# A change to a kernel

A Trainium2 kernel in Tile. Each change is traced through the code before it is run; then its result is given, and at the end why.

## The inputs

From the reference program:

~~~python
D_MODEL = 1024
BATCH = 1
SEQ = 512
DEPTH = 2
CTX_LEN = 256
GRID_W = 64
A_WIDTH = 512
A_GROUPS = 4
CHUNK = 128
B_HEADS = 8
B_QK_DIM = 64
B_V_DIM = 2 * B_QK_DIM
B_WIDTH = B_HEADS * B_V_DIM
QK_COLS = 2 * B_HEADS * B_QK_DIM
Q_BLOCK = 128
ROPE_THETA = 10000.0
C_WIDTH = 512
CONV_W = 3
N_BRANCH = 3
D_FF = 2816
EPS = 1e-6
A_U = 0
A_V = A_U + A_WIDTH
B_Q = A_V + A_WIDTH
B_K = B_Q + QK_COLS
B_V = B_K + QK_COLS
C_IN = B_V + B_WIDTH
GATE = C_IN + 3 * C_WIDTH
IN_COLS = GATE + N_BRANCH * D_MODEL
kernel_name = 'hybrid_sgu_diffattn_shortconv_dit'
_drawn_inputs = setup_inputs
def setup_inputs(seed: int = 0) -> dict:
    key = jax.random.key(seed)
    ks = jax.random.split(key, 32)
    D = D_MODEL
    def nrm(k, shape, scale):
        return jax.random.normal(k, shape, jnp.float32) * scale
    return {
        'x': nrm(ks[0], (BATCH, SEQ, D), 1.0),
        'c': nrm(ks[1], (BATCH, D), 1.0),
        'ctx': nrm(ks[2], (BATCH, CTX_LEN, D), 1.0),
        'c_ctx': nrm(ks[3], (D,), 1.0),
        'ada_w': nrm(ks[4], (DEPTH, D, 6 * D), 0.5 * D ** -0.5),
        'ada_b': nrm(ks[5], (DEPTH, 6 * D), 0.02),
        'norm1_g': 1.0 + nrm(ks[6], (DEPTH, D), 0.02),
        'norm2_g': 1.0 + nrm(ks[7], (DEPTH, D), 0.02),
        'w_in': nrm(ks[8], (DEPTH, D, IN_COLS), D ** -0.5),
        'sgu_ln_g': 1.0 + nrm(ks[9], (DEPTH, A_WIDTH), 0.02),
        'sgu_w': nrm(ks[10], (DEPTH, A_GROUPS, CHUNK, CHUNK), CHUNK ** -0.5),
        'sgu_b': 1.0 + nrm(ks[11], (DEPTH, A_GROUPS, CHUNK), 0.02),
        'q_norm_g': 1.0 + nrm(ks[12], (DEPTH, B_QK_DIM), 0.02),
        'k_norm_g': 1.0 + nrm(ks[13], (DEPTH, B_QK_DIM), 0.02),
        'lam_q1': nrm(ks[14], (DEPTH, B_QK_DIM), 0.1),
        'lam_k1': nrm(ks[15], (DEPTH, B_QK_DIM), 0.1),
        'lam_q2': nrm(ks[16], (DEPTH, B_QK_DIM), 0.1),
        'lam_k2': nrm(ks[17], (DEPTH, B_QK_DIM), 0.1),
        'subln_g': 1.0 + nrm(ks[18], (DEPTH, B_V_DIM), 0.02),
        'conv_w': nrm(ks[19], (DEPTH, CONV_W, C_WIDTH), CONV_W ** -0.5),
        'w_br_a': nrm(ks[20], (DEPTH, A_WIDTH, D), A_WIDTH ** -0.5),
        'w_br_b': nrm(ks[21], (DEPTH, B_WIDTH, D), B_WIDTH ** -0.5),
        'w_br_c': nrm(ks[22], (DEPTH, C_WIDTH, D), C_WIDTH ** -0.5),
        'w_out': nrm(ks[23], (DEPTH, D, D), D ** -0.5),
        'ffn_up': nrm(ks[24], (DEPTH, D, 2 * D_FF), D ** -0.5),
        'ffn_conv_w': nrm(ks[25], (DEPTH, CONV_W, 2 * D_FF), CONV_W ** -0.5),
        'ffn_conv_b': nrm(ks[26], (DEPTH, 2 * D_FF), 0.02),
        'ffn_down': nrm(ks[27], (DEPTH, D_FF, D), D_FF ** -0.5),
    }
def setup_inputs(seed=0):
    import zlib
    import numpy as np
    out = dict(_drawn_inputs(seed))
    spreads = {}
    factors = {'norm1_g': 4.613,
     'norm2_g': 17.838,
     'sgu_ln_g': 50.845,
     'sgu_b': 50.054,
     'q_norm_g': 32.15,
     'k_norm_g': 27.687,
     'lam_q1': 3.558,
     'lam_k1': 11.266,
     'lam_q2': 3.613,
     'lam_k2': 4.852,
     'subln_g': 200.0,
     'ffn_conv_b': 21.031}
    for name, (base, spread) in spreads.items():
        noise = np.random.default_rng([zlib.crc32(name.encode()), seed]).standard_normal(out[name].shape)
        drawn = base * np.exp(spread * noise) if base else spread * noise
        out[name] = __import__('jax').numpy.asarray(drawn.astype(out[name].dtype))
    for name, factor in factors.items():
        out[name] = (out[name] * factor).astype(out[name].dtype)
    return out
~~~

## The kernel

This version passes the check below. Parts that the changes do not touch are left out, as marked.

~~~python
import math
from contextlib import ExitStack
from itertools import islice
import numpy as np
import concourse.bass as bass
import concourse.tile as tile
from concourse import mybir
from concourse.masks import make_identity
F32 = mybir.dt.float32
F32R = mybir.dt.float32r
I32 = mybir.dt.int32
AF = mybir.ActivationFunctionType
ALU = mybir.AluOpType
AX = mybir.AxisListType
PSUM = bass.MemoryType.PSUM
DRAM = bass.MemoryType.DRAM
NL, NC, T, D = 512, 256, 768, 1024
NH, QD, VD = 8, 64, 128
FF = 2816
NFT = FF // 128
EPS = 1e-6
GROUPS = [(0, 8), (8, 16), (16, 22)]
C_U, C_VS, C_Q, C_K, C_V, C_C, C_G = 0, 512, 1024, 2048, 3072, 4096, 5632
PC_ADAB, PC_N1, PC_N2, PC_CW, PC_FW, PC_FB, PC_SUB, PC_LNG = 0, 48, 56, 64, 76, 208, 252, 253
PC_N = 257
RW_QG, RW_KG, RW_QS, RW_KS, RW_LAM, RW_N = 0, 64, 128, 192, 256, 512
N_HALF = 2 * (NH * 3 + 12 + 4 + 4 + 24 + 8 + 8 + 8 + 44 + 24)
N_ADA = 4 * 24
N_LAST = 3
N_VS = 2
def weave(*gens):
    act = [[g, 0.0, float(tot)] for g, tot in gens]
    while act:
        act.sort(key=lambda e: e[1] / e[2])
        e = act[0]
        try:
            e[1] += next(e[0])
        except StopIteration:
            act.remove(e)
class Stream:
    def __init__(self, nc, dram, pool, rbufs, sbufs):
        self.nc, self.dram, self.pool = nc, dram, pool
        self.rbufs, self.sbufs = rbufs, sbufs
        self.lo_eng = nc.vector
        self.keys, self.loaded, self.split = [], 0, 0
        self.raw, self.hl = {}, {}
    def load_to(self, n):
        n = min(n, N_HALF)
        while self.loaded < n:
            i = self.loaded
            t = self.pool.tile([128, 1024], F32, tag="wraw", bufs=self.rbufs, name="wraw")
            self.nc.sync.dma_start(t, self.dram[i])
            self.raw[i] = t
            self.loaded += 1
    def split_to(self, n):
        n = min(n, N_HALF)
        while self.split < n:
            i = self.split
            self.load_to(i + 1)
            raw = self.raw.pop(i)
            hi = self.pool.tile([128, 1024], F32R, tag="whi", bufs=self.sbufs, name="whi")
            lo = self.pool.tile([128, 1024], F32R, tag="wlo", bufs=self.sbufs, name="wlo")
            self.nc.scalar.copy(hi, raw)
            self.lo_eng.tensor_tensor(lo, raw, hi.bitcast(F32), ALU.subtract)
            self.hl[i] = (hi, lo)
            self.split += 1
    def take(self, *key, ahead=1):
        i = len(self.keys)
        self.keys.append(key)
        self.split_to(i + 1 + ahead)
        self.load_to(i + 1 + ahead + self.rbufs)
        return self.hl.pop(i)
    def ahead(self):
        i = len(self.keys) + 2
        self.split_to(i)
        self.load_to(i + self.rbufs)
class Raw:
    def __init__(self, nc, dram, pool, bufs):
        self.nc, self.dram, self.pool, self.bufs, self.limit = nc, dram, pool, bufs, 0
        self.keys, self.loaded, self.raw = [], 0, {}
    def load_to(self, n):
        while self.loaded < min(n, self.limit):
            i = self.loaded
            t = self.pool.tile([128, 1024], F32, tag="araw", bufs=self.bufs, name="araw")
            self.eng.dma_start(t, self.dram[i])
            self.raw[i] = t
            self.loaded += 1
    def start(self, pool, chunks, bufs, eng):
        self.eng = eng
        self.pool, self.bufs = pool, bufs
        self.limit = len(self.keys) + 4 * chunks
        self.load_to(len(self.keys) + min(bufs, 2))
    def take(self, *key):
        i = len(self.keys)
        self.keys.append(key)
        self.load_to(i + 1)
        return self.raw.pop(i)
class Net:
    def __init__(self, tc, d, out):
        self.tc, self.nc, self.d, self.out = tc, tc.nc, d, out
        self.later, self.pre, self.cp = [], {}, {}
        self.np = 0
    def rsqrt(self, pool, v, n, tag):
        y = pool.tile([128, n], F32, tag=tag + "y", bufs=1, name="rsy")
        t = pool.tile([128, n], F32, tag=tag + "t", bufs=1, name="rst")
        nv = pool.tile([128, n], F32, tag=tag + "n", bufs=1, name="rsn")
        self.rsqrt_in(y, v, t, nv)
        return y
    def rsqrt_in(self, y, v, t, nv):
        nc = self.nc
        nc.vector.tensor_scalar(y.bitcast(I32), v.bitcast(I32), 1, None, ALU.logical_shift_right)
        nc.vector.tensor_scalar(y.bitcast(I32), y.bitcast(I32), -1, 0x5F3759DF, ALU.mult, ALU.add)
        nc.vector.tensor_scalar(nv, v, -0.5, None, ALU.mult)
        for _ in range(3):
            nc.vector.tensor_tensor(t, y, y, ALU.mult)
            nc.vector.tensor_tensor(t, t, nv, ALU.mult)
            nc.vector.scalar_tensor_tensor(y, t, 1.5, y, ALU.add, ALU.mult)
    def split(self, hi, lo, x):
        self.nc.scalar.copy(hi, x)
        self.nc.vector.tensor_tensor(lo, x, hi.bitcast(F32), ALU.subtract)
    def gemm(self, w, ks, xs, segs, pss, c0=0, first=True, last=True):
        nc = self.nc
        hi, lo = w
        n = len(ks)
        for i, k in enumerate(ks):
            hh = hi[:, (c0 + k) * 128:(c0 + k + 1) * 128]
            hl = lo[:, (c0 + k) * 128:(c0 + k + 1) * 128]
            xh, xl = xs[k]
            st, sp = first and i == 0, last and i == n - 1
            for (o, m, _), ps in zip(segs, pss):
                nc.tensor.matmul(ps[:, :m], lhsT=hh, rhs=xh[:, o:o + m], start=st, stop=False)
                nc.tensor.matmul(ps[:, :m], lhsT=hh, rhs=xl[:, o:o + m], start=False, stop=False)
            for (o, m, _), ps in zip(segs, pss):
                nc.tensor.matmul(ps[:, :m], lhsT=hl, rhs=xh[:, o:o + m], start=False, stop=sp)
    def fm(self, key, ks=None, xs=None, segs=None, w=None, c0=0, ahead=True):
        segs = segs or self.segs
        w = w or self.ws.take(*key)
        pss = [self.mm.tile([128, 512], F32, tag="mm", name="mm") for _ in segs]
        self.gemm(w, ks or list(range(8)), xs or self.h, segs, pss, c0)
        if ahead:
            self.ws.ahead()
            self.flush()
        return pss
    def flush(self):
        todo, self.later = self.later, []
        for f in todo:
            f()
    def ada_fin(self, cols, l, n):
        for s, c in enumerate(cols):
            self.nc.vector.tensor_tensor(self.mod[l][s][:, 4 * n:4 * n + 4], c,
                                         self.pc[l][:, PC_ADAB + 4 * n:PC_ADAB + 4 * n + 4], ALU.add)
    def ada_pe(self, l, n):
        nc = self.nc
        ps = self.ad.tile([128, 512], F32, tag="ad", name="ad")
# ... lines 155 to 163 left out
        rows = self.small.tile([2, 512], F32, tag="adarow", bufs=1, name="adarow")
        nc.scalar.copy(rows, ps[0:2, :])
        yield 1000
        def fin():
            pt = self.ad.tile([128, 512], F32, tag="ad", name="ad")
            for i in range(4):
                nc.tensor.transpose(pt[:, 2 * i:2 * i + 2], rows[:, i * 128:(i + 1) * 128], self.ident[0:2, 0:2])
            pv = pt[:, 0:8].rearrange("p (i s) -> p s i", s=2)
            self.ada_fin([pv[:, s, :] for s in range(2)], l, n)
        yield fin
    def ada_dve(self, l, n):
        nc = self.nc
        ns = 2 if l == 0 or n < 4 else 1
        acc = [self.ast.pool.tile([128, 512], F32, tag=f"aacc{s}", bufs=2, name="aacc") for s in range(ns)]
# ... lines 178 to 190 left out
        def fin():
            pt = self.ad.tile([128, 512], F32, tag="ad", name="ad")
            for s in range(ns):
                for i in range(4):
                    nc.tensor.matmul(pt[:, 4 * s + i:4 * s + i + 1], lhsT=acc[s][:, i * 128:(i + 1) * 128],
                                     rhs=self.ones[:, 0:1], start=True, stop=True)
            self.ada_fin([pt[:, 4 * s:4 * s + 4] for s in range(ns)], l, n)
        yield fin
    def ada_chunks(self, f, lst):
        pend = None
        for l, n in lst:
            for i, r in enumerate(f(l, n)):
                if pend and i == 1:
                    pend()
                    pend = None
# ... lines 206 to 212 left out
    def scales(self, l, which):
        ns = 2 if l == 0 or which == 0 else 1
        b0 = 24 * which
        return [(self.small.tile([128, 8], F32, tag=f"A{s}", bufs=2, name="acol"), self.mod[l][s][:, b0:b0 + 8])
                for s in range(ns)]
    def scales_set(self, sc, l, which, c0=0, c1=8):
        g = (PC_N1, PC_N2)[which]
        for s, (a, _) in enumerate(sc):
            self.nc.vector.scalar_tensor_tensor(a[:, c0:c1], self.mod[l][s][:, 24 * which + 8 + c0:24 * which + 8 + c1],
                                                1.0, self.pc[l][:, g + c0:g + c1], ALU.add, ALU.mult)
    def sq_acc(self, pool, k, x, o, m):
        nc = self.nc
        if k == 0:
            if o == 0:
                self.acc = pool.tile([128, T], F32, tag="nacc", bufs=1, name="nacc")
            nc.scalar.activation(self.acc[:, o:o + m], x, AF.Square)
        else:
            s = pool.tile([128, T], F32, tag="nsq", bufs=2, name="nsq")
            nc.scalar.activation(s[:, o:o + m], x, AF.Square)
            nc.vector.tensor_tensor(self.acc[:, o:o + m], self.acc[:, o:o + m], s[:, o:o + m], ALU.add)
    def norm_stat(self, o, m):
        nc = self.nc
        nb = m // 128
        ps = self.ad.tile([128, 512], F32, tag="ad", name="st")
        for b in range(nb):
            nc.tensor.matmul(ps[:, b:b + 1], lhsT=self.acc[:, o + b * 128:o + (b + 1) * 128],
                             rhs=self.ones[:, 0:1], start=True, stop=True)
        v = self.small.tile([128, nb], F32, tag=f"nv{nb}", bufs=2, name="nv")
        nc.vector.tensor_scalar(v, ps[:, 0:nb], 1.0 / D, EPS, ALU.mult, ALU.add)
        return self.rsqrt(self.small, v, nb, f"n{nb}")
    def norm_rows(self, dst, r, m):
        nc = self.nc
        ps = self.ad.tile([128, 512], F32, tag="ad", name="st")
        for b in range(m // 128):
            nc.tensor.matmul(ps[:, b * 128:(b + 1) * 128], lhsT=r[:, b:b + 1].to_broadcast([128, 128]),
                             rhs=self.ident, start=True, stop=True)
        nc.scalar.copy(dst, ps[:, :m])
    def norm_h(self):
        self.h = []
        for k in range(8):
            hh = self.slots.tile([128, T], F32R, tag=f"H{2 * k}", name="hh")
            hl = self.slots.tile([128, T], F32R, tag=f"H{2 * k + 1}", name="hl")
            self.h.append((hh, hl))
    def norm_apply(self, tmp, sc, xs, rb, seg, cut=8):
        nc = self.nc
        o, m, s = seg
        a, b = sc[s]
        def scaled(k):
            t = tmp()[:, :m]
            nc.vector.scalar_tensor_tensor(t, xs[k], a[:, k:k + 1], rb, ALU.mult, ALU.mult)
            return t
# ... lines 264 to 272 left out
    def halves(self, pkeys, segs, evac):
        ws, pss = [], []
        def step(k, part, which=None):
            o = part[0]
            for i, key in enumerate(pkeys):
# ... lines 278 to 283 left out
                if len(pss[i]) == j:
                    pss[i].append(self.mm.tile([128, 512], F32, tag="mm", name="mm"))
                ps = pss[i][j] if j else pss[i][0][:, o:]
                self.gemm(ws[i], [k], self.h, [part], [ps], first=(k == 0), last=(k == 7))
        def finish(part, k0):
            n = len(pkeys)
            for i, key in enumerate(pkeys):
                for k in range(k0, 8):
                    step(k, part, i)
                evac(key, pss[i])
                if i < n - 1:
                    self.ws.split_to(len(self.ws.keys) + i + 1)
                    self.ws.load_to(len(self.ws.keys) + i + 1 + self.ws.rbufs)
        return step, finish
    def startup(self, xp, xt, load_x, pkeys, evac):
# ... lines 299 to 314 left out
        rb = xp.tile([128, T], F32, tag="rb", bufs=1, name="rb")
# ... lines 316 to 325 left out
        self.norm_h()
        step, finish = self.halves(pkeys, self.segs, evac)
        tmp = lambda: xp.tile([128, T], F32, tag="nsq", bufs=2, name="nt")
        ga, gb = (self.norm_apply(tmp, sc, [x[:, o:o + m] for x in xt], rb[:, o:o + m], (o, m, s), 4)
# ... lines 330 to 362 left out
    def parts(self):
        return [(0, 512, 0), (512, 256, 1)] if len(self.segs) == 2 else [(0, 256, 0), (256, 256, 0)]
    def boundary(self, pool, l, which, xt, pkeys, segs, evac, tail, xb=None, tmpb=None):
# ... lines 366 to 370 left out
        tmp = lambda: pool.tile([128, T], F32, tag="nsq", bufs=2, name="nt")
        rb = pool.tile([128, T], F32, tag="rb", bufs=1, name="rb")
# ... lines 373 to 379 left out
        for i, w in enumerate(ws):
            ps = self.mm.tile([128, 512], F32, tag="mm", name="mm")
            self.gemm(w, ks, xs, [parts[0]], [ps])
            resid(m0 + i, parts[0], ps)
        for i, w in enumerate(ws):
            ps = self.mm.tile([128, 512], F32, tag="mm", name="mm")
# ... lines 386 to 393 left out
        self.norm_h()
        step, finish = self.halves(pkeys, segs, evac)
        ga = self.norm_apply(tmp, sc, xa, rb[:, ao:ao + am], parts[0])
        next(ga)
# ... lines 398 to 420 left out
    def attn_load(self, l):
        nc = self.nc
        rl = self.slots.tile([128, T], F32, tag="A7", name="rl")
        nc.gpsimd.dma_start(rl[:, 0:RW_N], self.d["rows"][l:l + 1, :].to_broadcast([128, RW_N]))
        cs = self.slots.tile([128, T], F32, tag="B0", name="cs")[:, 0:512].rearrange("p (i b c) -> p i b c", i=2, b=4)
        nc.gpsimd.dma_start(cs, self.d["rope"])
        return rl, cs
    def attn_setup(self, l, pool, rl, cs):
        nc = self.nc
        row = rl[:, 0:RW_N]
        self.cosg = pool.tile([128, 2, 8, 64], F32, tag="cosg", name="cosg")
        self.sing = pool.tile([128, 2, 8, 64], F32, tag="sing", name="sing")
        self.gqk = pool.tile([128, 2, 64], F32, tag="gqk", name="gqk")
# ... lines 434 to 445 left out
        ls = pool.tile([128, 2], F32, tag="ls", name="ls")
        nc.vector.tensor_reduce(ls, lt, AX.X, ALU.add)
        nc.scalar.activation(ls, ls, AF.Exp)
        self.neglam = self.small.tile([128, 1], F32, tag="neglam", bufs=2, name="neglam")
        lam_init = 0.8 - 0.6 * math.exp(-0.3 * l)
        nc.vector.tensor_scalar(self.neglam, ls[:, 1:2], ls[:, 0:1], -lam_init, ALU.subtract, ALU.add)
    def qk_proj(self, l, h, pool, st):
# ... lines 453 to 455 left out
        zs = pool.tile([128, 2, 6, 128], F32, tag="zs", bufs=1, name="zs")
        ss = pool.tile([128, 3, 8], F32, tag="ss", bufs=1, name="ss")
        def stats(c):
            q0 = 0 if l == 0 or c < 2 else 1
            sq = pool.tile([128, 2, 256], F32, tag="rt", bufs=2, name="sq")
            nc.scalar.activation(sq[:, q0:], zs[:, q0:, 2 * c:2 * c + 2, :].rearrange("p q b c -> p q (b c)"), AF.Square)
            nc.vector.tensor_reduce(ss[:, c, 4 * q0:], sq[:, q0:].rearrange("p q (s c) -> p (q s) c", c=64), AX.X, ALU.add)
        for b in range(6 if l == 0 else 4):
            ps = self.mm.tile([128, 512], F32, tag="mm", name="mm")
# ... lines 465 to 480 left out
        if l == 1:
            ps = self.mm.tile([128, 512], F32, tag="mm", name="mm")
# ... lines 483 to 492 left out
            kc = pool.tile([128, 2, 4, 64], F32, tag="ry", bufs=2, name="kc").rearrange("p q s c -> p (q s c)")[:, :256]
            nc.scalar.copy(kc, ps[:, :256])
            yield 1300
            pt = self.mm.tile([128, 512], F32, tag="mm", name="mmT")
# ... lines 497 to 502 left out
    def qk_norm(self, l, h, pool, st):
        nc = self.nc
        ssf = st["ss"].rearrange("p c s -> p (c s)")
        if l == 1:
            nc.vector.memset(ssf[:, 16:20], 1.0)
        nc.vector.tensor_scalar(ssf, ssf, 1.0 / QD, EPS, ALU.mult, ALU.add)
        st["r"] = self.rsqrt(pool, ssf, 24, "qk")
    def qk_rope(self, l, c, pool, st):
# ... lines 511 to 516 left out
        yt = pool.tile([128, 2, 4, 64], F32, tag="ry", bufs=2, name="ry")
        y = yt[:, q0:]
        if c < 2:
            t2 = pool.tile([128, 2, 4, 64], F32, tag="rt", bufs=2, name="rt")
# ... lines 521 to 528 left out
        if q0 == 0:
            qs = pool.tile([128, 4, 192], F32R, tag="qs", bufs=2, name="qs")
# ... lines 531 to 533 left out
        ks = pool.tile([128, 4, 128], F32R, tag="ks", bufs=2, name="ks")
# ... lines 535 to 537 left out
    def qk_tr(self, l, h, pool, st):
        nc = self.nc
        qT = pool.tile([128, 2, 2, T], F32R, tag="qT", bufs=1, name="qT")
        kT = [self.slots.tile([128, T], F32R, tag=f"B{1 + a}", name="kT") for a in range(2)]
        st["rope", 1] = self.qk_rope(l, 1, pool, st)
        yield 1500
        for c in range(3):
            qs, ks = st.pop(("rope", c))
            t0 = c * 256
            for v in range(3):
                if v < 2 and c == 2 and l == 1:
                    continue
                pt = self.mm.tile([128, 512], F32R, tag="mm", name="mmT")
                for a in range(2):
                    for b in range(2):
                        src = qs[:, 2 * b + a, 64 * v:64 * v + 128] if v < 2 else ks[:, 2 * b + a, :]
                        nc.tensor.transpose(pt[:, (2 * a + b) * 128:(2 * a + b + 1) * 128], src, self.identr)
                pf = pt.bitcast(F32)
                if v < 2:
                    nc.scalar.copy(qT[:, v, :, t0:t0 + 256], pf.rearrange("p (a t) -> p a t", a=2))
                else:
                    for a in range(2):
                        nc.scalar.copy(kT[a][:, t0:t0 + 256], pf[:, 256 * a:256 * a + 256])
                    if c == 0:
                        st["rope", 2] = self.qk_rope(l, 2, pool, st)
                yield 600
        st["q"], st["k"] = qT, kT
    def v_proj(self, l, h, pool, st):
        nc = self.nc
        w = self.ws.take("v", l, h)
        zv = self.slots.tile([128, T], F32, tag="B0", name="zv")
        for o, m, _ in ((0, 512, 0), (512, 256, 1)):
            ps = self.mm.tile([128, 512], F32, tag="mm", name="mm")
            for q in range(4):
                self.gemm(w, [2 * q, 2 * q + 1], self.h, ((o, m, 0),), (ps,), first=(q == 0), last=(q == 3))
                if q < 3:
                    yield 2.6 * m
            if o:
                self.ws.ahead()
            nc.scalar.copy(zv[:, o:o + m], ps[:, :m])
            yield 2.6 * m
        st["zv"] = zv
    def v_tr(self, l, h, pool, st):
        nc = self.nc
        zv = st["zv"]
        vh = pool.tile([128, 6, 128], F32R, tag="vh", bufs=1, name="vh")
        vl = pool.tile([128, 6, 128], F32R, tag="vl", bufs=1, name="vl")
        st["vh"], st["vl"] = vh, vl
        for b0, nb in ((0, 4), (4, 2)):
            pt = self.mm.tile([128, 512], F32, tag="mm", name="mmT")
            for b in range(nb):
                nc.tensor.transpose(pt[:, b * 128:(b + 1) * 128], zv[:, (b0 + b) * 128:(b0 + b + 1) * 128], self.ident)
            pv = pt[:, :nb * 128].rearrange("p (b e) -> p b e", b=nb)
            nc.scalar.copy(vh[:, b0:b0 + nb, :], pv)
            nc.vector.tensor_tensor(vl[:, b0:b0 + nb, :], pv, vh[:, b0:b0 + nb, :].bitcast(F32), ALU.subtract)
            yield 430
    def c_first(self, key, pss, segs):
        _, l, b, i = key
        nc = self.nc
        if b == 1:
            self.cp[i] = self.slots.tile([128, T], F32, tag=("A4", "A5")[i], name="cp")
        for (o, m, _), ps in zip(segs, pss):
            p = self.cp[i][:, o:o + m]
            if b == 1:
                nc.scalar.copy(p, ps[:, :m])
            else:
                nc.vector.tensor_tensor(p, p, ps[:, :m], ALU.mult)
    def c_fill(self, l, pool, scr):
        nc = self.nc
        segs = self.segs
        n = sum(s[1] for s in segs)
        pc = self.pc[l]
        def half(b, i, evac, kind="c"):
            w = self.ws.take(kind, l, b, i) if kind == "c" else self.ws.take(kind, l, i)
            for o, m, _ in segs:
                ps = self.mm.tile([128, 512], F32, tag="mm", name="mm")
                for q in range(4):
                    self.gemm(w, [2 * q, 2 * q + 1], self.h, ((o, m, 0),), (ps,), first=(q == 0), last=(q == 3))
                    if q == 3:
                        if o == segs[-1][0]:
                            self.ws.ahead()
                        evac(o, m, ps)
                    yield 2.6 * m
        def mul(dst):
            def f(o, m, ps):
                nc.vector.tensor_tensor(dst[:, o:o + m], dst[:, o:o + m], ps[:, :m], ALU.mult)
            return f
        ps = self.cp
        def first(i):
            ps[i] = self.slots.tile([128, T], F32, tag="B7", name="cp")
            return half(1, i, lambda o, m, q: nc.scalar.copy(ps[i][:, o:o + m], q[:, :m]))
        for i in range(4):
            if i > 1:
                yield first(i)
            if i:
                yield half(2, i, mul(ps[i]))
            c = pool().tile([128, T], F32, tag="cc", bufs=1, name="cc")
            self.conv(c, ps[i], [pc[:, PC_CW + 4 * j + i:PC_CW + 4 * j + i + 1] for j in range(3)], None, segs)
            yield half(0, i, mul(c))
            nc.sync.dma_start(scr[i][:, :n], c[:, :n])
        self.vg = []
        for i in range(N_VS):
            v = self.slots.tile([128, T], F32, tag=("B0", "B7")[i], name="vg")
            self.vg.append(v)
            yield half(0, i, lambda o, m, q: nc.scalar.copy(v[:, o:o + m], q[:, :m]), "vs")
    def scores(self, pool, st, t0, k0, nk):
        nc = self.nc
        mn = self.small.tile([128, 2], F32, tag="mn", bufs=2, name="mn")
        sm = self.small.tile([128, 2], F32, tag="sm", bufs=2, name="sm")
        p, ss = [], []
        for a in range(2):
            if a == 0 or nk > 512:
                s = self.sp.tile([128, 1024], F32, tag="S", name="S")
            c0 = a * nk if nk <= 512 else 0
            for v in range(2):
                for o in range(0, nk, 512):
                    m = min(512, nk - o)
                    nc.tensor.matmul(s[:, c0 + o:c0 + o + m], lhsT=st["q"][:, v, a, t0:t0 + 128],
                                     rhs=st["k"][a][:, k0 + o:k0 + o + m], start=(v == 0), stop=(v == 1))
            ss.append(s[:, c0:c0 + nk])
        if nk <= 256:
            nc.vector.tensor_reduce(mn, s[:, :2 * nk].rearrange("p (a k) -> p a k", a=2), AX.X, ALU.min)
        for a in range(2):
            if nk > 256:
                nc.vector.tensor_reduce(mn[:, a:a + 1], ss[a], AX.X, ALU.min)
            if self.np % 3 < 2:
                pa = self.slots.tile([128, T], F32, tag=f"B{3 + 2 * (self.np % 3) + a}", name="pa")
            else:
                pa = pool.tile([128, T], F32, tag=f"p{a}", bufs=1, name="pa")
            nc.scalar.activation(pa[:, :nk], ss[a], AF.Exp, bias=mn[:, a:a + 1], scale=-1.0,
                                 accum_out=sm[:, a:a + 1])
            p.append(pa)
        self.np += 1
        return p, sm, nk
    def combine(self, p, sm, nk):
        nc = self.nc
        rc = self.small.tile([128, 2], F32, tag="rc", bufs=2, name="rc")
        nc.vector.reciprocal(rc, sm)
        c1 = self.small.tile([128, 1], F32, tag="c1", bufs=2, name="c1")
        nc.vector.tensor_scalar(p[0][:, :nk], p[0][:, :nk], rc[:, 0:1], None, ALU.mult)
        nc.vector.tensor_tensor(c1, rc[:, 1:2], self.neglam, ALU.mult)
        nc.vector.scalar_tensor_tensor(p[1][:, :nk], p[1][:, :nk], c1, p[0][:, :nk], ALU.mult, ALU.add)
        return p[1]
    def to_at(self, st, a, nk, j, pool):
        nc = self.nc
        if j == 0:
            st["ah"] = pool.tile([128, 6, 256], F32R, tag="ah", bufs=1, name="ah")
            st["al"] = pool.tile([128, 6, 256], F32R, tag="al", bufs=1, name="al")
        for b0 in range(0, nk // 128, 4):
            nb = min(4, nk // 128 - b0)
            pt = self.mm.tile([128, 512], F32, tag="mm", name="mmT")
            for b in range(nb):
                nc.tensor.transpose(pt[:, b * 128:(b + 1) * 128], a[:, (b0 + b) * 128:(b0 + b + 1) * 128], self.ident)
            pv = pt[:, :nb * 128].rearrange("p (b e) -> p b e", b=nb)
            dh = st["ah"][:, b0:b0 + nb, j * 128:j * 128 + 128]
            dl = st["al"][:, b0:b0 + nb, j * 128:j * 128 + 128]
            nc.scalar.copy(dh, pv)
            nc.vector.tensor_tensor(dl, pv, dh.bitcast(F32), ALU.subtract)
    def av(self, st, kt0, nkt, yb, t0):
        nc = self.nc
        po = self.mm.tile([128, 512], F32, tag="mm", name="mmT")
        for i in range(nkt):
            vh, vl = st["vh"][:, kt0 + i, :], st["vl"][:, kt0 + i, :]
            nc.tensor.matmul(po[:, :256], lhsT=vh, rhs=st["ah"][:, i, :], start=(i == 0), stop=False)
            nc.tensor.matmul(po[:, :256], lhsT=vh, rhs=st["al"][:, i, :], start=False, stop=False)
            nc.tensor.matmul(po[:, :256], lhsT=vl, rhs=st["ah"][:, i, :], start=False, stop=(i == nkt - 1))
        nc.scalar.copy(yb[:, t0:t0 + 256], po[:, :256])
    def attn(self, l, h, pool, st):
        yb = self.slots.tile([128, T], F32, tag=f"A{h}", name="yb")
# ... lines 707 to 712 left out
        for i in range(n + 4):
            if i >= 4 and (i - 4) % 2:
                tt, kk, nn = seq[i - 4]
                self.av(st, kk // 128, nn // 128, yb, tt - 128)
# ... lines 717 to 725 left out
    def subln(self, l, pool):
        nc = self.nc
        segs = self.segs
# ... lines 729 to 731 left out
        zsel = pool.tile([128, T], F32R, tag="yk", name="zsel")
        nc.vector.memset(zsel.bitcast(F32)[:, 0:256], 0.0)
        nc.vector.memset(zsel.bitcast(F32)[:, 127:128], 1.0)
        def square(h):
            q = self.slots.tile([128, T], F32, tag=("B6", "B1")[h % 2], name="ssq")
            nc.scalar.activation(q[:, :n], self.yb[h][:, :n], AF.Square)
            hi = pool.tile([128, T], F32R, tag="yk", name="sqh")
            lo = pool.tile([128, T], F32R, tag="yk", name="sql")
            self.split(hi[:, :n], lo[:, :n], q[:, :n])
            sq[h] = hi, lo
# ... lines 742 to 744 left out
        pss = [self.ad.tile([128, 512], F32, tag="ad", name="ssum") for _ in segs]
        for h in range(8):
            if h < 5:
                square(h + 3)
            for i, w in enumerate(sq.pop(h)):
                for (o, m, _), ps in zip(segs, pss):
                    nc.tensor.matmul(ps[:, :m], lhsT=zsel[:, 127 - h:255 - h], rhs=w[:, o:o + m],
                                     start=(h == 0 and i == 0), stop=(h == 7 and i == 1))
            yield 700
        v = pool.tile([128, T], F32, tag="yk", name="srs")
        for (o, m, _), ps in zip(segs, pss):
            nc.vector.tensor_scalar(v[0:8, o:o + m], ps[0:8, :m], 1.0 / VD, EPS, ALU.mult, ALU.add)
        yield 1500
        pt = self.ad.tile([128, 512], F32, tag="ad", name="ssum")
        for b in range(nb):
            nc.tensor.transpose(pt[:, b * 8:b * 8 + 8], v[0:8, b * 128:(b + 1) * 128], self.ident[0:8, 0:8])
        v2 = pool.tile([128, T], F32, tag="yk", name="srs")
# ... lines 762 to 765 left out
        rh = pool.tile([128, T], F32R, tag="yk", name="rh")
        rl = pool.tile([128, T], F32R, tag="yk", name="rl")
        for o, m, _ in segs:
            pt = self.ad.tile([128, 512], F32, tag="ad", name="ssum")
# ... lines 770 to 774 left out
        for h in range(8):
            sel = self.identr[0:8, h:h + 1].to_broadcast([8, 128])
            for o, m, _ in segs:
                ps = self.mm.tile([128, 512], F32, tag="mm", name="mm")
# ... lines 779 to 782 left out
            yield 700
    def conv(self, dst, src, w, bias, segs, srcs=None):
        nc = self.nc
        for i, (o, m, _) in enumerate(segs):
            s = src[:, o:o + m] if srcs is None else srcs[i][:, :m]
            if bias is None:
                nc.scalar.activation(dst[:, o:o + m], s, AF.Identity, scale=w[1])
            else:
                nc.scalar.activation(dst[:, o:o + m], s, AF.Identity, scale=w[1], bias=bias)
            nc.vector.scalar_tensor_tensor(dst[:, o + 1:o + m], s[:, :m - 1], w[0], dst[:, o + 1:o + m],
                                           ALU.mult, ALU.add)
            nc.vector.scalar_tensor_tensor(dst[:, o:o + m - 1], s[:, 1:], w[2], dst[:, o:o + m - 1],
                                           ALU.mult, ALU.add)
    def load_c(self, l, pool, scr):
# ... lines 797 to 799 left out
        for i in range(4):
            c = self.slots.tile([128, T], F32, tag=f"B{i}", name="cl")
# ... lines 802 to 804 left out
        for i in range(4):
            c = cl[i]
            yh = pool.tile([128, T], F32R, tag="yk", name="yh")
            yl = pool.tile([128, T], F32R, tag="yk", name="yl")
# ... lines 809 to 811 left out
    def branch_a(self, l, pool):
        nc = self.nc
        segs = self.segs
        n = sum(s[1] for s in segs)
        nb = n // 128
        pc = self.pc[l]
        wst = pool.tile([128, 4, 128], F32, tag="wst", name="wst")
        nc.gpsimd.dma_start(wst, self.d["wst"][l])
        bb = pool.tile([128, 4, 128], F32, tag="bb", name="bb")
# ... lines 821 to 824 left out
        for i in range(N_VS, 4):
            pv = self.fm(("vs", l, i))
            v = self.slots.tile([128, T], F32, tag=f"B{i}", name="vg")
# ... lines 828 to 831 left out
        vt = pool.tile([128, 6, 512], F32, tag="vt", name="vt")
        mv = pool.tile([128, 6, 2], F32, tag="mv", name="mv")
        self.ya = []
        us = {}
        def ugate(g):
            pu = self.fm(("u", l, g))
            u = self.slots.tile([128, T], F32, tag=("B4", "B5")[g % 2], name="ug")
            for (o, m, _), ps in zip(segs, pu):
                nc.scalar.activation(u[:, o:o + m], ps[:, :m], AF.Gelu_apprx_tanh)
            us[g] = u
        ugate(0)
        yield 7800
        for b in range(nb):
            pt = self.mm.tile([128, 512], F32, tag="mm", name="mm")
# ... lines 846 to 848 left out
            st6 = pool.tile([128, 6], F32, tag="st6", bufs=2, name="st6")
            nc.vector.bn_stats(st6, vt[:, b, :])
            nc.vector.bn_aggr(mv[:, b, :], st6)
        ve = pool.tile([128, nb], F32, tag="ve", name="ve")
# ... lines 853 to 858 left out
        for g in range(4):
            mx = self.slots.tile([128, T], F32, tag=("B6", "B7")[g % 2], name="mx")
            lng = pc[:, PC_LNG + g:PC_LNG + g + 1]
            for o, m, _ in segs:
                ps = self.mm.tile([128, 512], F32, tag="mm", name="mm")
# ... lines 864 to 871 left out
            yh = pool.tile([128, T], F32R, tag="yk", name="yh")
            yl = pool.tile([128, T], F32R, tag="yk", name="yl")
# ... lines 874 to 884 left out
    def gate(self, l, b, j, pool):
        nc = self.nc
        pg = self.fm(("g", l, b, j))
        s = pool.tile([128, T], F32, tag="t1", bufs=2, name="sg")
        for (o, m, _), ps in zip(self.segs, pg):
            nc.scalar.activation(s[:, o:o + m], ps[:, :m], AF.Sigmoid)
        return s
    def merge_ac(self, l, pool):
        nc = self.nc
        segs = self.segs
        n = sum(s[1] for s in segs)
        self.mp = []
        for j in range(8):
# ... lines 898 to 901 left out
            mp = self.slots.tile([128, T], F32, tag=f"B{j}", name="mp")
# ... lines 903 to 912 left out
    def merge_b(self, l, pool):
        nc = self.nc
        segs = self.segs
        n = sum(s[1] for s in segs)
        ybs = []
        for h in range(8):
            yh = pool.tile([128, T], F32R, tag="yk", name="ybh")
            yl = pool.tile([128, T], F32R, tag="yk", name="ybl")
# ... lines 921 to 923 left out
        for j in range(8):
# ... lines 925 to 930 left out
            mh = self.slots.tile([128, T], F32R, tag=f"A{j}", name="mh")
            ml = self.slots.tile([128, T], F32R, tag=f"B{j}", name="ml")
            self.split(mh[:, :n], ml[:, :n], sb[:, :n])
            self.m.append((mh, ml))
            yield 7800
    def residual(self, dst, x, ps, g, j, seg):
        _, m, s = seg
        self.nc.vector.scalar_tensor_tensor(dst, ps[:, :m], self.mod[self.l][s][:, g + j:g + j + 1], x,
                                            ALU.mult, ALU.add)
    def w_out(self, l, pool, xt):
        def resid(j, p, ps):
            x = xt[j][:, p[0]:p[0] + p[1]]
            self.residual(x, x, ps, 16, j, p)
            self.sq_acc(pool, j, x, *p[:2])
        for j in range(8 - N_LAST):
            po = self.fm(("wo", l, j), xs=self.m)
            for s, ps in zip(self.segs, po):
                resid(j, s, ps)
        return [("wo", l, j) for j in range(8 - N_LAST, 8)], list(range(8)), self.m, resid
    def up(self, pool, l, v, j, pu):
        pc = self.pc[l]
        c = pool.tile([128, T], F32, tag=f"c{v}", bufs=2, name="cv")
        f = NFT * v + j
        self.conv(c, None, [pc[:, PC_FW + 44 * q + f:PC_FW + 44 * q + f + 1] for q in range(3)],
                  pc[:, PC_FB + f:PC_FB + f + 1], self.segs, pu)
        return c
    def ffn(self, l, pool, resid):
        nc = self.nc
        segs = self.segs
        n = sum(s[1] for s in segs)
        pc = self.pc[l]
        for gi, (j0, j1) in enumerate(GROUPS):
            act = []
            for j in range(j0, j1):
# ... lines 965 to 974 left out
                def glu(cs=cs, i=j - j0):
                    nc.gpsimd.tensor_tensor(cs[1][:, :n], cs[1][:, :n], cs[0][:, :n], ALU.mult)
                    ah = self.slots.tile([128, T], F32R, tag=f"A{i}", name="ah")
                    al = self.slots.tile([128, T], F32R, tag=f"B{i}", name="al")
                    self.split(ah[:, :n], al[:, :n], cs[1][:, :n])
                    act.append((ah, al))
# ... lines 981 to 985 left out
            ks = list(range(j1 - j0))
            for mt in range(8 - N_LAST if gi == 2 and l == 0 else 8):
                pd = self.fm(("dn", l, gi, mt), ks=ks, xs=act)
                for s, ps in zip(segs, pd):
# ... lines 990 to 992 left out
    def run(self):
        tc, nc, d = self.tc, self.nc, self.d
        S_FULL, S_LAT = ((0, 512, 0), (512, 256, 1)), ((0, 512, 0),)
        def psum_all():
            es = ExitStack()
            self.ad = es.enter_context(tc.tile_pool(name="ad", bufs=2, space=PSUM))
            self.mm = es.enter_context(tc.tile_pool(name="mm", bufs=6, space=PSUM))
            return es
        def run(g):
            for _ in g:
                pass
        with tc.tile_pool(name="const", bufs=1) as const, tc.tile_pool(name="w", bufs=1) as wp, \
                tc.tile_pool(name="slots", bufs=1) as slots, tc.tile_pool(name="scr", bufs=1, space=DRAM) as scr:
            self.slots, self.small = slots, const
            cc = const.tile([128, 8, 2], F32, name="cc")
            nc.scalar.dma_start(cc, d["cc"])
            self.silu = const.tile([128, 8, 2], F32, name="silu")
# ... lines 1010 to 1012 left out
            self.ident = const.tile([128, 128], F32, name="ident")
            make_identity(nc, self.ident)
            self.identr = const.tile([128, 128], F32R, name="identr")
            nc.scalar.copy(self.identr, self.ident)
            self.ones = const.tile([128, 128], F32, name="ones")
            nc.vector.memset(self.ones, 1.0)
            self.pc, self.mod = [], []
            for l in range(2):
                t = const.tile([128, PC_N], F32, name=f"pc{l}")
                nc.scalar.dma_start(t, d["pcol"][l])
                self.pc.append(t)
                self.mod.append([const.tile([128, 48], F32, name=f"mod{l}{s}") for s in range(2)])
            xscr = scr.tile([8, 128, NL], F32, name="xscr")
            cscr = self.cscr = scr.tile([4, 128, T], F32, name="cscr")
            self.yb = [None] * 8
            xpool = tc.tile_pool(name="x0", bufs=1)
# ... lines 1029 to 1031 left out
            def load_x():
                t = xp.tile([128, T], F32, tag=f"x{len(xt)}", name="x")
                nc.sync.dma_start(t, d["xT"][len(xt)])
                xt.append(t)
# ... lines 1036 to 1041 left out
            for l in range(2):
# ... lines 1043 to 1045 left out
                if l:
                    gb = self.boundary(xp, l, 0, xt, ckeys(l), segs, lambda key, pss: self.c_first(key, pss, S_LAT), self.tail, xb,
                                       lambda: ap.tile([128, 512], F32, tag="rt", bufs=2, name="nt"))
# ... lines 1049 to 1053 left out
                with tc.tile_pool(name="attn", bufs=1) as ap, tc.tile_pool(name="pmm", bufs=4, space=PSUM) as self.mm, \
                        tc.tile_pool(name="ps", bufs=2, space=PSUM) as self.sp:
                    self.ws.lo_eng = nc.gpsimd
                    st = [dict() for _ in range(8)]
                    def fill(count):
                        while count:
                            g = next(cgen, None)
                            if g is None:
                                return
                            yield from g
                            count -= 1
                    chalf = 7800 if l == 0 else 5200
                    def project(h):
                        yield from self.qk_proj(l, h, ap, st[h])
                        vp = self.v_proj(l, h, ap, st[h])
                        yield next(vp)
                        self.qk_norm(l, h, ap, st[h])
                        yield next(vp)
                        yield next(vp)
                        st[h]["rope", 0] = self.qk_rope(l, 0, ap, st[h])
                        yield from vp
                    def turn(h, count):
                        weave((self.qk_tr(l, h, ap, st[h]), 6800), (fill(count), count * chalf))
                        run(self.v_tr(l, h, ap, st[h]))
# ... lines 1078 to 1094 left out
                self.subg = const.tile([128, 1], F32, tag="subg", bufs=1, name="subg")
                nc.vector.tensor_scalar(self.subg, self.pc[l][:, PC_SUB:PC_SUB + 1], 1.0 - lam_init, None, ALU.mult)
                with tc.tile_pool(name="yk", bufs=16) as yk:
                    class PP:
                        def __init__(self, tmp):
                            self.tmp = tmp
                        def tile(self, shape, dt, tag=None, bufs=None, name=None):
                            if tag == "yk":
                                return yk.tile(shape, dt, tag=tag, name=name)
                            return self.tmp.tile(shape, dt, tag=tag, bufs=bufs or 1, name=name)
                    with tc.tile_pool(name="tmpa", bufs=1) as tmp:
                        pp = PP(tmp)
                        weave((self.branch_a(l, pp), 62000 - 7800 * N_VS), (self.subln(l, pp), 20000))
                    with tc.tile_pool(name="tmpb", bufs=1) as tmp:
                        pp = PP(tmp)
                        def merge():
                            yield from self.merge_ac(l, pp)
                            yield from self.merge_b(l, pp)
                        self.ast.start(tmp, len(ada_m[l]), 2, nc.gpsimd)
                        weave((merge(), 312000), (self.ada_chunks(self.ada_dve, ada_m[l]), 9000 * len(ada_m[l]) + 1000))
                xpool = tc.tile_pool(name=f"x{l + 1}", bufs=1)
# ... lines 1116 to 1118 left out
                for k in range(8):
                    t = xp.tile([128, T], F32, tag=f"x{k}", name="x")
# ... lines 1121 to 1123 left out
                with tc.tile_pool(name="ff", bufs=1) as fp:
                    def evac(key, pss):
                        self.pre[key[2:]] = self.up(fp, l, *key[2:], pss)
                    self.boundary(xp, l, 1, xt, [("up", l, 0, 0), ("up", l, 1, 0), ("up", l, 0, 1)], self.segs, evac, tail)
                    xb = []
                    def resid(mt, s, ps, last, l=l):
                        o, m, _ = s
                        x = y = xt[mt][:, o:o + m]
                        if last and l == 0 and o:
                            if not xb:
                                for tag in ("A6", "B6", "B7"):
                                    t = slots.tile([128, T], F32, tag=tag, name="xb")
                                    xb.extend(t[:, i * 256:(i + 1) * 256] for i in range(3))
                            y = xb[mt]
                        self.residual(y, x, ps, 40, mt, s)
                        if last and l == 0:
                            if o == 0:
                                nc.sync.dma_start(xscr[mt], x)
# ... lines 1142 to 1148 left out
            xpool.__exit__(None, None, None)
        assert len(self.ws.keys) == N_HALF and len(self.ast.keys) == N_ADA, (len(self.ws.keys), len(self.ast.keys))
def build(nc, shapes):
    d = {n: nc.dram_tensor(n, s, F32, kind="ExternalInput").ap() for n, s in shapes.items()}
    out = nc.dram_tensor("outT", (8, 128, NL), F32, kind="ExternalOutput").ap()
    with tile.TileContext(nc) as tc:
        net = Net(tc, d, out)
        with tc.manual_schedule():
            net.run()
    return net
SHAPES = {
# ... lines 1160 to 1162 left out
def d_perm():
    return np.array([a * 32 + s * 16 + f for s in range(2) for a in range(2) for f in range(16)])
def rope_tables():
    tok = np.arange(NL)
    pos = np.stack([tok // 64, tok % 64], 1).astype(np.float32)
    inv = (np.float32(10000.0) ** (-np.arange(16, dtype=np.float32) / np.float32(16))).astype(np.float32)
    ang = (pos[:, :, None] * inv).reshape(NL, 32).astype(np.float64)
    cos, sin = np.cos(ang).astype(np.float32), np.sin(ang).astype(np.float32)
    c = np.concatenate([cos, cos], 1)
    s = np.concatenate([-sin, sin], 1)
    t = np.stack([c, s], 0).reshape(2, 4, 128, 64)
    return np.ascontiguousarray(t.transpose(2, 0, 1, 3))
def ktile(a):
    k, n = a.shape[0] // 128, a.shape[1]
    return a.reshape(k, 128, n).transpose(1, 0, 2).reshape(128, k * n)
def half_of(key, x):
    kind, l = key[0], key[1]
    w = x["w_in"][l]
    dp = d_perm()
    if kind == "qk":
        h, part = key[2], key[3]
        cols = np.concatenate([b + a * 512 + h * 64 + dp for b in (C_Q, C_K) for a in range(2)])
        return ktile(w[part * 512:(part + 1) * 512][:, cols])
    if kind == "v":
        return ktile(w[:, C_V + key[2] * 128:C_V + (key[2] + 1) * 128])
    if kind == "c":
        c0 = C_C + key[2] * 512 + key[3] * 128
        return ktile(w[:, c0:c0 + 128])
    if kind == "vs":
        c0 = C_VS + key[2] * 128
        return ktile(w[:, c0:c0 + 128])
    if kind == "u":
        c0 = C_U + key[2] * 128
        return ktile(w[:, c0:c0 + 128])
    if kind == "g":
        c0 = C_G + key[2] * 1024 + key[3] * 128
        return ktile(w[:, c0:c0 + 128])
    if kind == "wac":
        j = key[2]
        return np.concatenate([ktile(x["w_br_a"][l][:, j * 128:(j + 1) * 128]),
                               ktile(x["w_br_c"][l][:, j * 128:(j + 1) * 128])], 1)
    if kind == "wb":
        return ktile(x["w_br_b"][l][:, key[2] * 128:(key[2] + 1) * 128])
    if kind == "wo":
        return ktile(x["w_out"][l][:, key[2] * 128:(key[2] + 1) * 128])
    if kind == "up":
        c0 = key[2] * FF + key[3] * 128
        return ktile(x["ffn_up"][l][:, c0:c0 + 128])
    assert kind == "dn"
    j0, j1 = GROUPS[key[2]]
    return ktile(x["ffn_down"][l][j0 * 128:j1 * 128, key[3] * 128:(key[3] + 1) * 128])
def cols(a):
    return a.reshape(-1, 128).T
# ... lines 1216 to 1242 left out
def kernel(**inputs):
    import concourse.bacc as bacc
    from concourse.bass_utils import run_bass_kernel_spmd
    x = {n: np.asarray(a) for n, a in inputs.items()}
    nc = bacc.Bacc("TRN2", target_bir_lowering=False, num_devices=1)
    net = build(nc, SHAPES)
    r = run_bass_kernel_spmd(nc, [layout(x, net)], core_ids=[0])
    o = r.results[0]["outT"]
    return np.ascontiguousarray(o.reshape(D, NL).T).reshape(1, NL, D)
~~~

## The check

Each version is built for the chip and then run in the instruction-level simulator with its race detector on. The run must end, and the outputs must be finite and agree with the reference within bounds. A version can fail by a data race, a semaphore race, a deadlock, NaN or inf, wrong values, a read of memory that it has not written, or a refusal by the build. The simulator fills memory that was never written with NaN and refuses most reads of bytes that still belong to an earlier tile. Tile gives a tile its slot at its first write; tiles of one tag take their slots in the order in which the code first writes them, while other ready work may be reordered; a deadlock over slots is found when the kernel is built.

## Change 1, to the kernel above

~~~diff
--- before.py
+++ after.py
@@ -607,12 +607,14 @@
         segs = self.segs
         n = sum(s[1] for s in segs)
         pc = self.pc[l]
-        def half(b, i, evac, kind="c"):
+        def half(b, i, evac, kind="c", mid=None):
             w = self.ws.take(kind, l, b, i) if kind == "c" else self.ws.take(kind, l, i)
             for o, m, _ in segs:
                 ps = self.mm.tile([128, 512], F32, tag="mm", name="mm")
                 for q in range(4):
                     self.gemm(w, [2 * q, 2 * q + 1], self.h, ((o, m, 0),), (ps,), first=(q == 0), last=(q == 3))
+                    if mid and q == 1 and o == segs[-1][0]:
+                        mid()
                     if q == 3:
                         if o == segs[-1][0]:
                             self.ws.ahead()
@@ -632,8 +634,9 @@
             if i:
                 yield half(2, i, mul(ps[i]))
             c = pool().tile([128, T], F32, tag="cc", bufs=1, name="cc")
-            self.conv(c, ps[i], [pc[:, PC_CW + 4 * j + i:PC_CW + 4 * j + i + 1] for j in range(3)], None, segs)
-            yield half(0, i, mul(c))
+            def conv():
+                self.conv(c, ps[i], [pc[:, PC_CW + 4 * j + i:PC_CW + 4 * j + i + 1] for j in range(3)], None, segs)
+            yield half(0, i, mul(c), mid=conv)
             nc.sync.dma_start(scr[i][:, :n], c[:, :n])
         self.vg = []
         for i in range(N_VS):
~~~

### Trace

1. The diff, hunk by hunk.
 - Hunk 1: `half` in `c_fill` gains `mid=None`. After the `q == 1` gemm of the segment with `o == segs[-1][0]`, it calls `mid()`. Touched: the order of instructions around PSUM tag "mm"; no tag or shape changes.
 - Hunk 2: the direct `self.conv(c, ps[i], ...)` becomes a closure `conv`, handed to `half(0, i, mul(c), mid=conv)`. Touched: tile `c` (tag "cc", bufs=1, [128, T] F32), `self.cp[i]`, and the `pc` columns.

2. Closure binding. Could `conv` see a later `i` or `c`? `fill` does `g = next(cgen, None)` and then `yield from g`, so a half is drained before `cgen` is resumed. Inside that window `i`, `c` and `ps` keep the values of their trip. `ps` inside `half` is a local of `half`; `conv` refers to the `ps = self.cp` of `c_fill`. The names are right.

3. Who writes `cp[i]` before `conv` reads it? For i = 0 no half precedes in `c_fill`; `c_first` writes "A4" by `nc.scalar.copy` and then multiplies. For i = 1 the `half(2, 1, mul(ps[1]))` is drained first. For i = 2 and 3, `first(i)` and then `half(2, i, ...)` are drained. So the conv source is complete, and `yield from` order settles it.

4. Segment count. `self.segs` is set in lines left out. `S_FULL, S_LAT = ((0, 512, 0), (512, 256, 1)), ((0, 512, 0),)` gives the two candidates. `chalf = 7800 if l == 0 else 5200` prices one half: with 2.6*m per q step, a half costs 4*2.6*768 = 7987 for two segments and 4*2.6*512 = 5325 for one. The latter matches l = 1 and the former l = 0. Also `qk_proj` handles 6 blocks at l = 0 and 4 otherwise. Layer 0 therefore has segments (0,512) and (512,256).

5. Layer 1, by hand: the only segment is also the last, `segs[-1][0]` = 0. q = 0 gemm, q = 1 gemm, `mid()` writes c[:, 0:512] (ScalarE Identity with scale, then two VectorE taps), q = 2, q = 3, and `evac` multiplies c by the PSUM tile. `c` is written before it is read. This layer holds.

6. Layer 0, first trip, i = 0. `c = pool().tile(...)` is symbolic and nothing has written it. Segment (0,512): q = 0; q = 1, where the test `o == segs[-1][0]` compares 0 with 512 and is false, so no `mid()`; q = 2; q = 3, where `evac(0, 512, ps)` runs `nc.vector.tensor_tensor(dst[:, o:o + m], dst[:, o:o + m], ps[:, :m], ALU.mult)` with dst = c. That reads c[:, 0:512] before any instruction has written it. Does any earlier line write `c`? The removed direct call to `self.conv` was the only one, and it used to write both segments before the half started. The first access to tile "cc" is now this in-place multiply.

7. What those bytes hold. Tag "cc" has one slot, and this is the first tile of that tag made here, so the bytes are either never written (filled with NaN) or left by something else that had that SBUF range. Either way the multiply reads contents that do not belong to `c`.

8. What follows in the same trip. Segment (512,256): q = 1 passes the test, and `mid()` runs `self.conv` over all of `segs`. Its first instruction, `nc.scalar.activation(dst[:, o:o + m], s, AF.Identity, scale=w[1])`, overwrites c[:, 0:512]. A NaN from step 6 would be wiped, but the gate product for columns 0 to 511 is wiped too. Then q = 3 multiplies only c[:, 512:768]. The DMA to `scr[0]` would carry an ungated convolution in 512 columns, hence also wrong values, for i = 0 to 3 alike.

9. Other places. `mid()` sits between two gemm calls of an open PSUM group: the conv runs on ScalarE and VectorE and touches no PSUM tile, since `srcs` is None, so the group in "mm" is undisturbed. Shapes and operands of `conv` are unchanged.

10. Weighing. The unwritten read at layer 0, i = 0 does not depend on schedule and comes before the value loss of step 8. The multiply reads `c` ahead of its first proper write, so the expected stop is at that read; the wrong values stand behind it.

Verdict before the run: it reads memory that it has not written, or goes out of bounds (chance of passing: 2 in 100).

### Result

The version read memory that it had not written, or went out of bounds.

~~~text
RuntimeError: Attempt to read data for sbuf tensor cc_908 (id: 155) accessed memory that's potentially conflicting with
  - nacc_129 (line 227, 
~~~

## Trying a fix

Step 6 found this fault, and step 7 its second case: `cc_908` (id: 155) is `c`, read by the layer 0 multiply before any write, over bytes of `nacc_129`, the `self.acc` tile made at line 227 in `sq_acc`. The message is cut after that line number.

~~~diff
--- before.py
+++ after.py
@@ -614,5 +614,5 @@
                 for q in range(4):
                     self.gemm(w, [2 * q, 2 * q + 1], self.h, ((o, m, 0),), (ps,), first=(q == 0), last=(q == 3))
-                    if mid and q == 1 and o == segs[-1][0]:
+                    if mid and q == 1 and o == segs[0][0]:
                         mid()
                     if q == 3:
~~~

`mid()` now runs once, after the second of four gemm calls of the first segment. `conv` writes both segments of `c` before either `evac` multiplies them, which also removes the loss of gating from step 8. Layer 1 is unchanged. Tile counts and space stay the same. The remaining risk is `cp[i]` living half a segment longer; its drained generator still precedes the next `first(i)`, so the risk is small. Chance of passing: 94 in 100.

The patched version passed the check.

The run confirms that starting `mid()` in the first segment closes the fault; the patched version was not run on a chip. It is a cure: both ranges of `c` are written before either multiply, and no wait is added for the check's sake. It keeps the conv inside the open matmul group, but at layer 0 gives up its place in the last segment. The printed code shows no other caller that passes `mid`.

## Why change 1 failed

The rule comes from the check's text: most reads may not touch bytes that still belong to an earlier tile, and a tile gets its slot only at its first write. In the passing kernel `self.conv(...)` wrote every segment before `half(0, i, mul(c))` began.

A chip would be harmed too: by the code, the late conv overwrites c[:, 0:512] and the gate product with it, so at layer 0 512 columns would go out ungated (not run).

The trace in hindsight. The forecast was right, by the true cause. Step 6 decided it, comparing 0 with 512 and showing the multiply ahead of the first write. The message settles the open choice of step 7: the bytes belonged to an earlier tile. Step 8's second fault, the lost gate in 512 columns, was not reached; the patched version lacks it, since its one conv call covers both segments before the first multiply. Step 4 inferred the segments, as the assignment of `self.segs` is left out. Step 2 relied on `cgen`, and step 3 on `ckeys`, whose definitions are left out.

To carry over. When an initialising write is moved into a loop that also updates the tile in place per segment, run the first segment by hand and check that its range is written before its own update. A condition met only in the last segment leaves the earlier ones unwritten when they are updated, and a late write that covers them too wipes those updates.
